# A change to a kernel

A Trainium2 kernel in raw Bass. Each change is traced through the code before it is run; then its result is given, and at the end why.

## The inputs

From the reference program:

~~~python
D_MODEL = 1024
BATCH = 1
SEQ = 512
DEPTH = 2
DEC_BATCH = 8
DEC_SEQ = 1
PAST_LEN = 2048
PAGE_SIZE = 128
N_A_LAYERS = DEPTH // 2
N_B_LAYERS = DEPTH - N_A_LAYERS
D_FF = 2816
HG_HEADS = 8
HG_DK = D_MODEL // HG_HEADS
HG_DV = D_MODEL // HG_HEADS
HG_CHUNK = 64
MLA_HEADS = 8
QK_NOPE = 128
QK_ROPE = 64
V_HEAD = 128
KV_RANK = 256
Q_RANK = 384
ROPE_THETA = 10000.0
Q_BLOCK = 128
EPS = 1e-6
SM_SCALE = (QK_NOPE + QK_ROPE) ** -0.5
kernel_name = 'hgrn2_mla_yoco_macaron_step'
_drawn_inputs = setup_inputs
def setup_inputs(seed: int = 0) -> dict:
    key = jax.random.key(seed)
    ks = iter(jax.random.split(key, 40))
    D = D_MODEL
    n_pages = PAST_LEN // PAGE_SIZE
    n_pool = (DEC_BATCH * n_pages * 5) // 4
    def nrm(shape, scale):
        return scale * jax.random.normal(next(ks), shape, jnp.float32)
    def gain(shape):
        return 1.0 + nrm(shape, 0.02)
    page_table = jax.random.permutation(next(ks), n_pool)[: DEC_BATCH * n_pages]
    page_table = page_table.reshape(DEC_BATCH, n_pages).astype(jnp.int32)
    return {
        'x_prompt': nrm((BATCH, SEQ, D), 1.0),
        'x_sample': nrm((DEC_BATCH, DEC_SEQ, D), 1.0),
        'c_prompt': nrm((BATCH, D), 1.0),
        'c_sample': nrm((DEC_BATCH, D), 1.0),
        'state_hgrn': nrm((N_A_LAYERS, DEC_BATCH, HG_HEADS, HG_DK, HG_DV), 0.5),
        'cache_ckv': nrm((n_pool, PAGE_SIZE, KV_RANK), 1.0),
        'cache_krope': nrm((n_pool, PAGE_SIZE, QK_ROPE), 1.0),
        'page_table': page_table,
        'w_ada': nrm((DEPTH, D, 9 * D), 0.5 * D ** -0.5),
        'b_ada': nrm((DEPTH, 9 * D), 0.02),
        'g_norm': gain((DEPTH, 3, D)),
        'w_ffn_gu': nrm((DEPTH, 2, D, 2 * D_FF), D ** -0.5),
        'w_ffn_down': nrm((DEPTH, 2, D_FF, D), D_FF ** -0.5),
        'hg_w_in': nrm((N_A_LAYERS, D, 4 * D), D ** -0.5),
        'hg_lb': nrm((N_A_LAYERS + 1, D), 0.5),
        'hg_g_out': gain((N_A_LAYERS, D)),
        'hg_w_out': nrm((N_A_LAYERS, D, D), D ** -0.5),
        'kv_w_ada': nrm((D, 2 * D), 0.5 * D ** -0.5),
        'kv_b_ada': nrm((2 * D,), 0.02),
        'kv_g_norm': gain((D,)),
        'kv_w_down': nrm((D, KV_RANK + QK_ROPE), D ** -0.5),
        'kv_g_latent': gain((KV_RANK,)),
        'kv_w_uk': nrm((KV_RANK, MLA_HEADS, QK_NOPE), KV_RANK ** -0.5),
        'kv_w_uv': nrm((KV_RANK, MLA_HEADS, V_HEAD), KV_RANK ** -0.5),
        'q_w_down': nrm((N_B_LAYERS, D, Q_RANK), D ** -0.5),
        'q_g_norm': gain((N_B_LAYERS, Q_RANK)),
        'q_w_up': nrm((N_B_LAYERS, Q_RANK, MLA_HEADS, QK_NOPE + QK_ROPE), Q_RANK ** -0.5),
        'attn_w_out': nrm((N_B_LAYERS, MLA_HEADS * V_HEAD, D), (MLA_HEADS * V_HEAD) ** -0.5),
        'g_final': gain((D,)),
    }
def setup_inputs(seed=0):
    import zlib
    import numpy as np
    out = dict(_drawn_inputs(seed))
    spreads = {}
    factors = {'cache_ckv': 5.157,
     'cache_krope': 8.0,
     'g_norm': 3.114,
     'hg_g_out': 8.0,
     'kv_g_norm': 8.438,
     'kv_g_latent': 8.012,
     'q_g_norm': 8.0,
     'g_final': 2.732,
     'kv_b_ada': 2.759}
    for name, (base, spread) in spreads.items():
        noise = np.random.default_rng([zlib.crc32(name.encode()), seed]).standard_normal(out[name].shape)
        drawn = base * np.exp(spread * noise) if base else spread * noise
        out[name] = __import__('jax').numpy.asarray(drawn.astype(out[name].dtype))
    for name, factor in factors.items():
        out[name] = (out[name] * factor).astype(out[name].dtype)
    return out
~~~

## The kernel

This version passes the check below. Parts that the changes do not touch are left out, as marked.

~~~python
from contextlib import ExitStack, contextmanager
import concourse.bass as bass
from concourse import mybir
F32 = mybir.dt.float32
F32R = mybir.dt.float32r
U32 = mybir.dt.uint32
I32 = mybir.dt.int32
ALU = mybir.AluOpType
ACT = mybir.ActivationFunctionType
AX_X = mybir.AxisListType.X
P = 128
D = 1024
KD = D // P
NP = 512
NS = 8
NT = NP + NS
HT = NT // 2
NX = NT + 2
HIDDEN = (slice(0, HT), slice(HT, NT))
# ... lines 20 to 24 left out
H = 8
# ... lines 26 to 36 left out
RAW = 4
AHEAD = 2
SLOT = 2048
LAND = 64
ADA_K = 2
ADA_S = KD // ADA_K
# ... lines 43 to 45 left out
C_L0, C_KV, C_L1 = 0, 72, 88
NMOD = 160
V_NORM, V_FINAL, V_KVN, V_LAT, V_Q, V_HG, V_LB = 0, 48, 56, 64, 66, 69, 77
NVEC = 93
# ... lines 50 to 53 left out
ADA_FIRST = 2
LATE = 26
ADA_ROUNDS = {(0, 0): (3, 2), (0, 1): (3, 2), (1, 0): (3, 0), (1, 1): (0, 0)}
def _stream():
    def ffn(l, j):
        out = []
# ... lines 60 to 67 stand in the diff
class Tally:
    def __init__(self):
        self.n, self.per, self.i = {}, {}, None
    def add(self, key, by=1):
        self.n[key] = self.n.get(key, 0) + by
    def at(self, key, extra=0, times=1):
        v = self.n.get(key, 0) * times + extra
        if self.i is not None and self.per.get(key, 0):
            return self.i * (self.per[key] * times) + v
        return v
# ... lines 78 to 82 left out
    def loop(self, eng, count, per):
        before = dict(self.n)
# ... lines 85 to 88 left out
        for k in list(self.n):
            step = self.n[k] - before.get(k, 0)
# ... lines 91 to 115 stand in the diff
def build(nc, a, y_prompt, y_sample, st_prompt, st_sample, ckv_prompt, kr_prompt, ckv_sample, kr_sample):
    ctx = ExitStack()
    with ctx:
        at = [(nc.sbuf_base + 63) // 64 * 64]
# ... lines 120 to 136 left out
        def sem(name):
            return ctx.enter_context(nc.semaphore(name))
        x = place("x", [P, KD, NT])
        hn = at[0]
        hn_hi = place("hn_hi", [P, KD, NX], F32R)
        hn_lo = place("hn_lo", [P, KD, NX], F32R)
# ... lines 143 to 146 left out
        bias = place("bias", [P, NMOD])
        vec = place("vec", [P, NVEC])
# ... lines 149 to 156 left out
        ones = place("ones", [P, P])
        eps = place("eps", [P, 1])
# ... lines 159 to 168 left out
        idx = place("idx", [P, NS], I32)
# ... lines 170 to 183 left out
        sq = place("sq", [P, 2, NT])
        root = place("root", [P, NT])
        rstd = place("rstd", [P, NT])
        tn = place("tn", [P, 2, NT])
        ar = at[0] = scr + 16704
        end = nc.sbuf_usable_end
# ... lines 190 to 201 left out
        (og, gg, qs, fg, kk, vv), e3 = group(
            ar, ("og", [P, H, NT], F32), ("gg", [P, H, NT], F32), ("qs", [P, 2, NT], F32), ("fg", [P, 2, NT], F32),
            ("kk", [P, 2, NT], F32), ("vv", [P, 2, NT], F32))
        (sgs, s1), e19 = group(scr, ("sgs", [P, 2, NT], F32), ("s1", [P, NT], F32))
        sgx, s2 = sgs[:, 0, :], sgs[:, 1, :]
        (attn, vn, kn_n, tot), e4 = group(
# ... lines 208 to 214 stand in the diff
            after_hnb, ("z", [P, QK, NT], F32), ("zr", [P, NT], F32), ("nat", [P, 2, KV + ROPE], F32))
# ... lines 216 to 247 left out
        pair = [ps[:, 2 * b:2 * b + 2, 0:HT] for b in range(3)]
        def two(ap):
            return ap.rearrange("p (h n) -> p h n", h=2)
# ... lines 251 to 257 left out
        slot_used = sem("slot_multiplied")
# ... lines 259 to 268 left out
        chain = sem("vector_step")
# ... lines 270 to 273 left out
        sq_done = sem("squares_made")
        stats_done = sem("squares_summed")
        root_done = sem("root_taken")
        x_root_s = sem("sample_root_taken")
        amod_done = sem("modulation_ready")
# ... lines 279 to 285 stand in the diff
        up_read = sem("up_chunk_read")
        hid_done = sem("hidden_chunk_split")
        res_done = sem("residual_chunk_multiplied")
        x_upd = sem("x_chunk_updated")
# ... lines 290 to 294 left out
        i_read = sem("i_chunk_read")
        q_ready = sem("recurrent_query_ready")
        v_ready = sem("recurrent_value_ready")
        g_ready = sem("recurrent_gate_ready")
        g_read = sem("g_chunk_read")
        fk_done = sem("forget_and_key_made")
        att_done = [sem(f"att_bank_multiplied{j}") for j in range(2)]
        att_read = [sem(f"att_bank_read{j}") for j in range(2)]
# ... lines 303 to 361 left out
        ada_v = [a["w_ada"][l].rearrange("(k p) n -> p k n", p=P) for l in range(2)]
        kvada_v = a["kv_w_ada"].rearrange("(k p) n -> p k n", p=P)
# ... lines 364 to 367 left out
        hgo_v = a["hg_w_out"][0].rearrange("(k p) n -> p k n", p=P)
# ... lines 369 to 379 left out
        def _(sp):
# ... lines 381 to 389 left out
            def columns(view, col, width, k0=0, kn=KD):
                h = (kn + 1) // 2
                def loads(w):
                    d = w[:, 0:kn * width].rearrange("p (k n) -> p k n", k=kn)
                    return [(d[:, 0:h, :], view[:, k0:k0 + h, bass.ds(col, width)]),
                            (d[:, h:kn, :], view[:, k0 + h:k0 + kn, bass.ds(col, width)])]
                return slot(loads)
# ... lines 397 to 401 left out
            def ada(view, col, s):
                columns(view, col, D, ADA_K * s, ADA_K)
# ... lines 404 to 424 left out
            def hgrn_project(h, g0):
                def loads(w):
                    d = w.rearrange("p (k g n) -> p k g n", k=KD, g=2)
                    return [(d[:, :, g, :], hg_v[:, :, g0 + g, bass.ds(h * P, P)]) for g in range(2)]
                slot(loads)
# ... lines 430 to 432 left out
            ffn(0, 0, ada_v[0], ADA_FIRST * D)
            for g in range(2):
# ... lines 435 to 452 stand in the diff
                             kvd_v[:, :, KV:KV + ROPE]) for s in range(2)])
            ffn(1, 0, ada_v[1], 6 * D)
# ... lines 455 to 563 left out
        def _(pe):
            T = Tally()
            def split():
                T.add("lo")
                pe.wait_ge(split_done, T.at("lo"))
            def slabs(kn, width):
                b = T.n.get("slot", 0) % RAW
                return (w_hi[:, b, 0:kn * width].rearrange("p (k n) -> p k n", k=kn),
                        w_lo[b][:, 0:kn * width].rearrange("p (k n) -> p k n", k=kn))
# ... lines 573 to 579 left out
            def tile(m, halves, wh, wl, xh, xl, start, stop):
                for t in range(2):
                    mm = passes(m, t, halves[t], wh, wl, xh, xl, start, stop)
                return mm
            def chunk(m, halves, hi, lo, col, xh, xl, kn):
                for k in range(kn):
                    mm = tile(m, halves, hi[:, k, col:col + P], lo[:, k, col:col + P], xh[:, k, :], xl[:, k, :],
                              k == 0, k == kn - 1)
                return mm
# ... lines 589 to 607 left out
            def ada_comb():
                pe.wait_ge(rows_copied, T.at("ada"))
                if T.n.get("comb", 0) or T.i is not None:
                    pe.wait_ge(mods_added, T.at("comb"))
                for j in range(2):
                    mm = pe.transpose(ps[:, 7, j * P:(j + 1) * P], rows[:, j * P:(j + 1) * P], ident)
                mm.then_inc(comb_done, 1)
                T.add("comb")
# ... lines 616 to 632 left out
            def fresh_pair(hi, lo, xh, xl, stats, released=None):
# ... lines 634 to 654 left out
                ends = []
                for m in range(2):
                    c = slice(m * P, (m + 1) * P)
                    for k in range(KD):
# ... lines 659 to 672 stand in the diff
                pe.wait_ge(gate_read, T.at("up", 1))
                if first:
                    pe.wait_ge(x_upd, T.at("res", 1))
# ... lines 676 to 715 left out
            def ffn(l, j, xh, xl, hid, stats=True):
                due = False
                for half, mn in ((0, MFA), (1, MFB)):
# ... lines 719 to 737 left out
                    T.add("hid", mn)
# ... lines 739 to 760 stand in the diff
                    pe.wait_ge(att_read[b], T.at(f"att{b}", 1))
                    T.add("att")
                    T.add(f"att{b}")
                    return ps[:, 4 + b, :], att_done[b]
                for kind, j, n in events:
# ... lines 766 to 772 left out
                    elif kind == "tiles":
                        for idx in range(j, j + n):
                            c, k = divmod(idx, KD)
                            hi, lo = slabs(KD, 2 * P)
                            if k == 0:
# ... lines 778 to 787 left out
                                else:
                                    pe.wait_ge(f_read, T.at("proj", 1))
                            col = (c % 2) * P
                            mm = tile(c % 2, NORMED, hi[:, k, col:col + P], lo[:, k, col:col + P], hn_hi[:, k, :],
                                      hn_lo[:, k, :], k == 0, k == 7)
                            if k == 7:
                                mm.then_inc(slot_used if c % 2 else proj_mid, 1)
                                if c % 2:
# ... lines 796 to 807 stand in the diff
                        pe.wait_ge(fk_done, T.at("head", 1))
                        pe.wait_ge(q_ready, T.at("head", 1))
                        for c in range(4):
                            mm = pe.transpose(out[:, c * P:(c + 1) * P], vv[:, q, c * P:(c + 1) * P], ident)
                        mm.then_inc(done, 1)
# ... lines 813 to 840 left out
                    elif kind == "out":
# ... lines 842 to 849 left out
                        mm.then_inc(done, 1)
                    elif kind == "outs":
                        out, done = att()
                        pe.wait_ge(ss_done, T.at("head", 3, 2))
# ... lines 854 to 880 stand in the diff
            pe.transpose(ps[:, 5, 0:NVEC], vrow[:], ident[0:NVEC, 0:NVEC])
            pe.transpose(ps[:, 5, 128:128 + C_L1], brow0[:], ident[0:C_L1, 0:C_L1])
# ... lines 883 to 895 left out
            for _ in range(ADA_FIRST):
                for s in range(ADA_S):
                    ada(s)
# ... lines 899 to 912 stand in the diff
            pe.wait_ge(x_upd, T.at("res", 1))
            z_end, slot_end = fresh_pair(hi, lo, hn_hi, hn_lo, True, (x_upd, T.at("res", 2)))
            z_end.then_inc(z_done, 1)
            slot_end.then_inc(slot_used, 1)
# ... lines 917 to 1143 left out
                    mm = pe.matmul(o, wl, ol_hi[:, r, :, h], start=False, stop=(r == 1))
# ... lines 1145 to 1151 stand in the diff
                s, n = (slice(t * P, (t + 1) * P), P) if t < 4 else (slice(NP, NT), NS)
# ... lines 1153 to 1171 left out
        def _(act):
# ... lines 1173 to 1186 left out
            def ada(slab):
                split_hi()
                if slab == ADA_S - 1:
                    act.wait_ge(slot_used, T.at("slot", 1))
                    if T.n.get("ada", 0) or T.i is not None:
                        act.wait_ge(comb_done, T.at("ada"))
                    act.activation(rows[:], ps[:, 6, 0:ADA_W], ACT.Copy).then_inc(rows_copied, 1)
                    T.add("ada")
                T.add("slot")
# ... lines 1196 to 1206 left out
            def x_square(c, wait=None):
                if wait is not None:
                    act.wait_ge(*wait)
                if c >= 2:
                    act.wait_ge(xsq_added, T.at("xn", c - 1, KD - 1))
                act.activation(sq[:, c % 2, :], x[:, c, :], ACT.Square).then_inc(xsq_done, 1)
            def updated(c):
                return x_upd, T.at("res", 3 + c)
# ... lines 1215 to 1220 left out
            def scaled(c, xh):
                if c == 0:
                    act.wait_ge(amod_done, T.at("norm", 1))
                    T.add("norm")
                act.activation(xh[:, c, 0:NP], x[:, c, 0:NP], ACT.Copy, scale=amod[:, c, 0:1]).then_inc(aff_done, 1)
# ... lines 1226 to 1255 left out
            def out_projection(xh):
                for c in range(0, KD, 2):
                    split_hi()
                    T.add("slot")
                    for n in (c, c + 1):
# ... lines 1261 to 1266 stand in the diff
                    T.add("att")
                    T.add(f"att{b}")
                    return ps[:, 4 + b, :], att_done[b], T.at(f"att{b}"), att_read[b]
                for kind, j, n in events:
                    if kind in ("tiles", "fresh"):
                        if j in (0, LATE) or n == 16:
                            split_hi()
                        for c in range(4):
# ... lines 1275 to 1290 left out
                            else:
                                act.wait_ge(g_read, T.at("proj", 1))
                                act.wait_ge(q_ready, T.at("proj", 1))
                                hn = 0 if h is None else h + 1
                                act.activation(sgx.unsqueeze(1), gg[:, bass.ds(hn, 1), :], ACT.Sigmoid, bias=bcol[:, 4:5]
# ... lines 1296 to 1305 stand in the diff
                        act.activation(vn[:].rearrange("p c k -> p (c k)"), src, ACT.Copy).then_inc(read, 1)
                    elif kind == "kt":
                        src, done, count, read = att()
                        act.wait_ge(done, count)
                        act.activation(kn_n[:].rearrange("p c k -> p (c k)"), src, ACT.Copy).then_inc(read, 1)
                    elif kind == "outer":
                        src, done, count, read = att()
# ... lines 1313 to 1317 left out
                        mm.then_inc(read, 1)
                    elif kind == "out":
                        src, done, count, read = att()
                        act.wait_ge(done, count)
                        act.activation(og[:, bass.ds(h, 1), 0:NP], src.unsqueeze(1), ACT.Copy).then_inc(read, 1)
# ... lines 1323 to 1355 stand in the diff
            for _ in range(AHEAD):
                split_hi()
# ... lines 1358 to 1361 left out
            act.activation(vec[:], ps[:, 5, 0:NVEC], ACT.Copy).then_inc(start_c, 1)
# ... lines 1363 to 1371 left out
            for c in range(KD):
                x_square(c, (x_placed, KD + 1))
# ... lines 1374 to 1386 stand in the diff
                act.activation(dst, dst, ACT.Identity, bias=bcol[:, n % 3:n % 3 + 1]).then_inc(z_ready, 1)
            split_hi()
# ... lines 1389 to 1416 left out
            def att():
                b = T.n.get("att", 0) % 2
                T.add("att")
                T.add(f"att{b}")
                return ps[:, 4 + b, :], att_done[b], T.at(f"att{b}"), att_read[b]
# ... lines 1422 to 1509 left out
        def _(dve):
            T = Tally()
            def link(ins):
                ins.then_inc(chain, 1)
                T.add("chain")
                dve.wait_ge(chain, T.at("chain"))
# ... lines 1516 to 1540 left out
            def ada_slot():
                split_lo()
                T.add("slot")
            def split_act(src, hi, lo, done=None):
                link(dve.tensor_copy(hi, src))
                ins = dve.tensor_tensor(lo, src, hi, ALU.subtract)
                if done is not None:
                    ins.then_inc(done, 1)
# ... lines 1549 to 1556 left out
            def make_gate(base, factor):
                dve.wait_ge(mods_added, T.at("comb"))
                if T.n.get("res", 0):
                    dve.wait_ge(x_upd, T.at("res", 2, 2))
                link(dve.tensor_scalar(gate[:], mods[:, base:base + KD, :].rearrange("p c s -> p (c s)"), factor, None,
                                       ALU.mult))
# ... lines 1563 to 1572 left out
            def scaled(c, xh, xl):
                dve.wait_ge(aff_done, T.at("hn", c + 1))
                dve.scalar_tensor_tensor(xl[:, c, 0:NP], x[:, c, 0:NP], amod[:, c, 0:1], xh[:, c, 0:NP], ALU.mult,
                                         ALU.subtract).then_inc(hn_done, 1)
# ... lines 1577 to 1582 left out
            def norm(xh, xl):
                T.add("xn")
                dve.wait_ge(x_root_s, T.at("xn"))
                link(dve.reciprocal(rs8[:], root8[:]))
                samples(xh, xl)
                dve.wait_ge(x_root, T.at("xn"))
                dve.reciprocal(rstd[:, 0:NP], root[:, 0:NP])
                link(dve.memset(rstd[:, NP:NT], 1.0))
            def column(n, m):
                return dve.tensor_copy(bcol[:, n:n + 1], ps[:, 2 * m + 1, HT:HT + 1])
            def hidden(m, hid, col=None, fresh=None):
# ... lines 1594 to 1607 left out
                dve.tensor_tensor(two(hf[:]), pair[1], two(rstd[:]), ALU.mult).then_inc(up_read, 1)
                dve.wait_ge(up_read, T.at("up", 2))
                dve.wait_ge(silu_done, T.at("up", 1))
                link(dve.scalar_tensor_tensor(hf[:], hf[:], bcol[:, 2 + b:3 + b], sg[:, b, :], ALU.add, ALU.mult))
# ... lines 1612 to 1620 stand in the diff
                g0 = gate[:, bass.ds(c * SEQS, 1)]
                link(dve.tensor_tensor(t9[:, m, 0:NS], pair[m][:, 1, HT - NS:HT], gate[:, bass.ds(c * SEQS + 1, NS)],
# ... lines 1623 to 1628 left out
            def prepared(c, xh, xl):
                add_square(c)
                if xh is not None:
                    scaled(c, xh, xl)
# ... lines 1633 to 1647 left out
            def ffn(l, j, gate_base, hid, fresh=None, following=None, col=0):
                due = None
                for half, mn in ((0, MFA), (1, MFB)):
# ... lines 1651 to 1665 left out
                    else:
                        modulation(*following)
# ... lines 1668 to 1673 stand in the diff
                xh, xl = following[2:]
# ... lines 1675 to 1684 left out
            def hgrn_step(events, q, h, hnext, ada_col=None):
                def att():
                    b = T.n.get("att", 0) % 2
                    T.add("att")
                    T.add(f"att{b}")
                    return ps[:, 4 + b, :], att_done[b], T.at(f"att{b}"), att_read[b]
                for kind, j, n in events:
                    if kind in ("tiles", "fresh"):
# ... lines 1693 to 1721 left out
                    elif kind == "finish":
# ... lines 1723 to 1726 left out
                        elif j == 1:
# ... lines 1728 to 1730 left out
                            dve.tensor_scalar(kk[:, 1 - q, :], s2, ub, None, ALU.mult).then_inc(fk_done, 1)
                        else:
                            dve.wait_ge(act_part, T.at("proj", 2, 2))
                            g = gg[:, bass.ds(hnext, 1), :]
# ... lines 1735 to 1744 stand in the diff
                        src, done, count, read = att()
                        dve.wait_ge(done, count)
# ... lines 1747 to 1779 left out
                    elif kind == "outer":
# ... lines 1781 to 1783 left out
                        if j == 0:
                            dve.wait_ge(ss_in[q], T.at(f"head{q}", 16, 16))
                        for b in range(4):
                            t = 4 * j + b
                            ins = dve.scalar_tensor_tensor(ss[:, q, t, :], ss[:, q, t, :], fg[:, q, NP + t:NP + t + 1],
                                                           kvo[:, b, :], ALU.mult, ALU.add)
# ... lines 1790 to 1813 stand in the diff
                link(dve.reciprocal(tn[:, 1, :], root[:]))
# ... lines 1815 to 1818 left out
            dve.sem_inc(up_read, 1)
# ... lines 1820 to 1849 left out
            for c in range(KD):
                if c < KD - 1:
                    add_square(c)
# ... lines 1853 to 1866 stand in the diff
                    dve.wait_ge(z_done, 1 + 2 * (n // 3))
                else:
                    dve.wait_ge(slot_used, T.at("slot", 1))
# ... lines 1870 to 1908 left out
            def att():
                b = T.n.get("att", 0) % 2
                T.add("att")
                T.add(f"att{b}")
                return ps[:, 4 + b, :], att_done[b], T.at(f"att{b}"), att_read[b]
# ... lines 1914 to 2057 left out
_OUTS = [(1, NP, D), (NS, 1, D), (1, 1, H, P, P), (1, NS, H, P, P), (1, NP, KV), (1, NP, ROPE), (NS, 1, KV),
# ... lines 2059 to 2095 left out
    outs = [nc.dram_tensor(f"out_{i}", s, _mybir.dt.float32, kind="ExternalOutput").ap() for i, s in enumerate(_OUTS)]
# ... lines 2097 to 2099 left out
~~~

## The check

Each version is built for the chip and then run in the instruction-level simulator with its race detector on. The run must end, and the outputs must be finite and agree with the reference within bounds. A version can fail by a data race, a semaphore race, a deadlock, NaN or inf, wrong values, a read of memory that it has not written, or a refusal by the build. The simulator fills memory that was never written with NaN and refuses most reads of bytes that still belong to an earlier tile.

## Change 1, to the kernel above

~~~diff
--- before.py
+++ after.py
@@ -60,8 +60,8 @@
         for mn, rounds in zip((MFA, MFB), ADA_ROUNDS[l, j]):
             out += [SLOT, 0] * (ADA_S * rounds) + [SLOT] * (mn - ADA_S * rounds) + [mn // 2 * 256] * 8
         return out
-    hgrn = [SLOT, 0, 0, SLOT, 0, 0] + [SLOT, 0, SLOT, 0] * 7 + [0] * 2
-    return ([0] * (ADA_S * ADA_FIRST) + ffn(0, 0) + hgrn + [SLOT] * 4 + ffn(0, 1) + [SLOT, KD * P] + ffn(1, 0)
+    hgrn = [SLOT, 0, 0, SLOT, 0, 0] + [SLOT, 0, SLOT, 0] * 8
+    return ([0] * (ADA_S * ADA_FIRST) + ffn(0, 0) + hgrn + [SLOT] * 2 + ffn(0, 1) + [SLOT, KD * P] + ffn(1, 0)
             + [SLOT, KD * P] + [QK * 384, RK * 256, RK * 256] * 4 + [RK * D] + [SLOT] * 4 + ffn(1, 1))
 STREAM = _stream()
 SLOTS = len(STREAM)
@@ -91,25 +91,26 @@
             assert step == per.get(k, 0), (k, step, per.get(k, 0))
             self.n[k] = before.get(k, 0) + count * step
         self.per = {}
-def hgrn_events(project, slab=None):
-    t = (lambda a, n: [("tiles", a, n)]) if project else (lambda a, n: [])
-    ada = (lambda j: [("ada", slab + j, 0)]) if slab is not None else (lambda j: [])
-    comb = (lambda j: [("comb", j, 0)]) if slab == ADA_S - 2 else (lambda j: [])
+def hgrn_events(slab, normed=True):
+    t = lambda a, n: [("tiles", a, n)]
     g = lambda kind, j=0: [(kind, j, 0)]
-    fin = (lambda c: [("finish", c, 0)]) if project else (lambda c: [])
-    return (g("vt") + t(0, 3) + g("level", 0) + t(3, 3) + g("level", 1) + t(6, 3) + g("level", 2) + fin(0) + t(9, 3)
-            + g("level", 3) + t(12, 2) + g("outer", 0) + t(14, 2) + ada(0) + g("level", 4) + fin(1) + t(16, 2)
-            + g("level", 5) + t(18, 2) + g("outer", 1) + t(20, 2) + g("level", 6) + t(22, 2) + g("level", 7)
-            + t(24, 2) + g("kt") + t(26, 2) + g("state") + t(28, 2) + g("out") + t(30, 2) + ada(1)
-            + g("outs") + comb(0) + fin(3))
+    ada = lambda j: g("ada", slab + j)
+    norm = lambda kind: g(kind) if normed else []
+    comb = g("comb") if slab == ADA_S - 2 else []
+    return (g("vt") + t(0, 3) + g("level", 0) + t(3, 3) + g("level", 1) + t(6, 3) + g("level", 2) + g("finish", 0)
+            + t(9, 3) + g("level", 3) + t(12, 2) + g("outer", 0) + t(14, 2) + ada(0) + g("level", 4) + g("finish", 1)
+            + norm("square") + t(16, 2) + g("level", 5) + t(18, 2) + g("outer", 1) + t(20, 2) + g("level", 6) + t(22, 2)
+            + norm("stat") + g("level", 7) + t(24, 2) + g("outs", normed) + g("kt") + t(26, 2) + g("state") + norm("invert")
+            + t(28, 2) + g("out") + t(30, 2) + ada(1) + comb + g("finish", 3) + norm("apply") + g("end"))
 def last_events():
-    events, out, h = hgrn_events(False), [], 0
-    for e in events:
-        out.append(e)
-        if e[0] in ("level", "outer") and h < H - 1:
-            out.append(("norm", h, 0))
-            h += 1
-    return out + [("norm", n, 0) for n in range(h, H + 1)]
+    t = lambda a, n: [("first_out", a, n)]
+    g = lambda kind, j=0: [(kind, j, 0)]
+    return (g("vt") + t(0, 2) + g("level", 0) + t(2, 2) + g("level", 1) + t(4, 2) + g("level", 2) + t(6, 2)
+            + g("level", 3) + t(8, 2) + g("outer", 0) + t(10, 2) + g("level", 4) + g("square", 1) + t(12, 2) + g("level", 5)
+            + t(14, 2) + g("ada", 2) + g("outer", 1) + t(16, 2) + g("level", 6) + t(18, 2) + g("stat") + g("level", 7)
+            + g("outs", True) + t(20, 2) + g("kt") + t(22, 2) + g("state") + g("invert") + g("out") + g("apply")
+            + t(24, 2) + g("end") + g("square", 2) + t(26, 2) + g("stat") + g("stats") + g("invert") + g("apply", 2) + t(28, 4)
+            + g("ada", 3) + g("comb"))
 def project_events():
     return [("fresh", 0, 16), ("finish", 0, 0), ("ada", 0, 0), ("ada", 1, 0), ("finish", 1, 0), ("tiles", 16, 16),
             ("ada", 2, 0), ("ada", 3, 0), ("comb", 0, 0), ("finish", 3, 0)]
@@ -208,7 +209,6 @@
             scr + 8448, ("attn", [P, NP], F32), ("vn", [P, 4, P], F32), ("kn_n", [P, 4, P], F32),
             ("tot", [P, NP], F32))
         (o_hi, o_lo), _ = group(ar, ("o_hi", [P, H, NT], F32R), ("o_lo", [P, H, NT], F32R))
-        norm_root, norm_t = [kk[:, 0, :], vv[:, 0, :]], [qs[:, 0, :], fg[:, 0, :]]
         (ss,), e5 = group(lat, ("ss", [P, 2, NS, P], F32))
         (kvo, st), e6 = group(e5, ("kvo", [P, 4, P], F32), ("st", [P, 4, P], F32))
         (z, zr, nat), e7 = group(
@@ -279,7 +279,11 @@
         aff_done = sem("modulated_chunk")
         hn_done = sem("hn_chunk_split")
         hs_done = sem("hn_samples_split")
+        head_sq = sem("head_squared")
+        head_root = sem("head_root_taken")
+        head_root_s = sem("head_sample_root_taken")
         head_hi = sem("head_normed")
+        o_part = sem("out_chunk_multiplied")
         silu_done = sem("gate_silu_taken")
         gate_done = sem("gate_chunk_multiplied")
         gate_read = sem("gate_chunk_read")
@@ -435,18 +439,17 @@
                 hgrn_project(0, 2 * g)
                 ada(ada_v[0], 7 * D, 2 * g)
                 ada(ada_v[0], 7 * D, 2 * g + 1)
-            for n, (view, col) in enumerate(((ada_v[0], 8 * D), (kvada_v, 0), (kvada_v, D))):
-                for q in range(2):
-                    for g in range(2):
-                        hgrn_project(2 * n + q + 1, 2 * g)
-                        ada(view, col, 2 * q + g)
+            turns = [(ada_v[0], 8 * D), (kvada_v, 0), (kvada_v, D), (ada_v[1], 0)]
+            for h in range(1, H):
+                for g in range(2):
+                    hgrn_project(h, 2 * g)
+                    view, col = turns[(h - 1) // 2]
+                    ada(view, col, 2 * ((h - 1) % 2) + g)
             for g in range(2):
-                hgrn_project(7, 2 * g)
-                ada(ada_v[1], 0, g)
-            for s in range(2, ADA_S):
-                ada(ada_v[1], 0, s)
-            for m in range(4):
-                columns(hgo_v, m * 256, 256)
+                columns(hgo_v, g * 512, 512, 0, 4)
+                ada(ada_v[1], 0, 2 + g)
+            for g in range(2):
+                columns(hgo_v, g * 512, 512, 4, 4)
             ffn(0, 1, ada_v[1], D)
             columns(kvd_v, 0, 256)
             slot(lambda w: [(w[:, 0:KD * P].rearrange("p (k n) -> p k n", k=KD)[:, :, s * ROPE:(s + 1) * ROPE],
@@ -659,14 +662,6 @@
                         mm = passes(m, 1, NORMED[1], hi[:, k, c], lo[:, k, c], xh[:, k, :], xl[:, k, :], k == 0, k == KD - 1)
                     ends.append(mm)
                 return ends
-            def out_pair(hi, lo, xh, xl):
-                for k in range(KD):
-                    pe.wait_ge(head_hi, k + 1)
-                    ends = []
-                    for m in range(2):
-                        c = slice(m * P, (m + 1) * P)
-                        ends.append(tile(m, HIDDEN, hi[:, k, c], lo[:, k, c], xh[:, k, :], xl[:, k, :], k == 0, k == KD - 1))
-                return ends
             def hidden(xh, xl, fresh=False, combine=False, first=False, stats=True):
                 hi, lo = slabs(KD, 2 * P)
                 split()
@@ -739,22 +734,39 @@
                     down(mn // 2, hid)
                 if due:
                     ada_comb()
-            def out_projection(xh, xl, fresh):
+            def out_projection(xh, xl):
                 for s in range(4):
                     hi, lo = slabs(KD, 256)
                     split()
-                    if fresh and s == 0:
-                        pe.wait_ge(x_upd, T.at("res", 2))
-                        ends = out_pair(hi, lo, xh, xl)
                     for m in range(2):
-                        if fresh and s == 0:
-                            mm = ends[m]
-                        else:
-                            pe.wait_ge(x_upd, T.at("res", m + 1))
-                            mm = chunk(m, HIDDEN, hi, lo, m * P, xh, xl, KD)
-                        mm.then_inc(slot_used if m else res_done, 1)
+                        pe.wait_ge(x_upd, T.at("res", m + 1))
+                        chunk(m, HIDDEN, hi, lo, m * P, xh, xl, KD).then_inc(slot_used if m else res_done, 1)
                     T.add("slot")
                     T.add("res", 2)
+            def out_tile(c, k, k0):
+                hi, lo = slabs(4, 512)
+                if k == k0:
+                    if c % 4 == 0:
+                        split()
+                    pe.wait_ge(x_upd, T.at("res", c + 1))
+                col = (c % 4) * P
+                mm = tile(c % 2, HIDDEN, hi[:, k - k0, col:col + P], lo[:, k - k0, col:col + P], o_hi[:, k, :], o_lo[:, k, :],
+                          k == k0, k == k0 + 3)
+                if k == k0 + 3:
+                    mm.then_inc(slot_used if c % 4 == 3 else o_part, 1)
+                    if c % 4 == 3:
+                        T.add("slot")
+            def second_out():
+                for c in range(2):
+                    for k in range(4, 7):
+                        out_tile(c, k, 4)
+                pe.wait_ge(head_hi, H)
+                for c in range(2):
+                    out_tile(c, 7, 4)
+                for c in range(2, KD):
+                    for k in range(4, KD):
+                        out_tile(c, k, 4)
+                T.add("res", KD)
             def hgrn_step(events, q, first):
                 def att():
                     b = T.n.get("att", 0) % 2
@@ -796,12 +808,29 @@
                                     T.add("slot")
                                 if c == 3:
                                     T.add("proj")
-                    elif kind == "norm":
-                        hgrn_norm(j)
+                    elif kind == "first_out":
+                        for idx in range(j, j + n):
+                            c, k = divmod(idx, 4)
+                            if idx == 0:
+                                pe.wait_ge(i_read, T.at("proj"))
+                                pe.wait_ge(head_hi, 4)
+                            if idx == 4:
+                                pe.wait_ge(g_read, T.at("proj"))
+                            out_tile(c, k, 0)
+                            if idx == 31:
+                                T.add("res", KD)
                     elif kind == "ada":
                         ada(j)
                     elif kind == "comb":
                         ada_comb()
+                    elif kind == "stat":
+                        pe.wait_ge(head_sq, T.at("ns", 1))
+                        out, done = att()
+                        pe.matmul(out, ones[:], s1[:, 0:NP], start=True, stop=True).then_inc(done, 1)
+                        T.add("ns")
+                    elif kind == "stats":
+                        out, done = att()
+                        pe.matmul(out[:, 0:NS], ones[:], s1[:, NP:NT], start=True, stop=True).then_inc(done, 1)
                     elif kind == "vt":
                         out, done = att()
                         pe.wait_ge(v_ready, T.at("head", 1))
@@ -854,27 +883,11 @@
                         for b in range(NS):
                             mm = pe.matmul(out[:, b:b + 1], ss[:, q, b, :], qs[:, q, NP + b:NP + b + 1],
                                            start=True, stop=True)
+                        if j:
+                            mm = pe.matmul(out[:, NS:2 * NS], ones[:], s1[:, NP:NT], start=True, stop=True)
                         mm.then_inc(done, 1)
+                    elif kind == "end":
                         T.add("head")
-            def hgrn_norm(h):
-                if h == H:
-                    pe.wait_ge(root_done, T.at("root"))
-                    return
-                pe.wait_ge(sq_done, T.at("sq", 1))
-                if h == 0:
-                    pe.wait_ge(i_read, T.at("proj"))
-                    pe.wait_ge(g_read, T.at("proj"))
-                if h >= 2:
-                    pe.wait_ge(root_done, T.at("root", -1))
-                for t in range(2):
-                    mm = pe.matmul(pair[h % 2][:, t, :], ones[:], sq[:, h % 2, t * HT:(t + 1) * HT], start=True, stop=True)
-                mm.then_inc(stats_done, 1)
-                T.add("sq")
-                T.add("root")
-                if h < 2:
-                    ada(2 + h)
-                if h == 1:
-                    ada_comb()
             pe.wait_ge(s_in, 16 * 13)
             for c in range(KD):
                 pe.transpose(ps[:, 4, c * SEQS:(c + 1) * SEQS], cr[:, c * P:(c + 1) * P], ident[0:SEQS, 0:SEQS])
@@ -899,14 +912,14 @@
                 ada_comb()
             ffn(0, 0, hn_hi, hn_lo, hidden_a)
             hgrn_step(project_events(), 1, True)
-            per = {"slot": 8, "lo": 4, "ada": 1, "comb": 1, "proj": 2, "att": 30, "att0": 15, "att1": 15, "level": 16,
-                   "head": 2}
+            hgrn_step(hgrn_events(0, False), 0, False)
+            per = {"slot": 8, "lo": 4, "ada": 1, "comb": 1, "proj": 2, "att": 32, "att0": 16, "att1": 16, "level": 16,
+                   "head": 2, "ns": 2}
             with T.loop(pe, 3, per):
-                for q in range(2):
-                    hgrn_step(hgrn_events(True, 2 * q), q, False)
-            hgrn_step(hgrn_events(True, 0), 0, False)
+                for q in (1, 0):
+                    hgrn_step(hgrn_events(2 * q), q, False)
             hgrn_step(last_events(), 1, False)
-            out_projection(o_hi, o_lo, True)
+            second_out()
             ffn(0, 1, hn_hi, hn_lo, hidden_a)
             hi, lo = slabs(KD, 256)
             split()
@@ -1145,7 +1158,7 @@
             mm.then_inc(slot_used, 1)
             T.add("slot")
             pe.wait_ge(os_split, 1)
-            out_projection(hn_hi, hn_lo, False)
+            out_projection(hn_hi, hn_lo)
             ffn(1, 1, hnb_hi, hnb_lo, hidden_b)
             def turn_y(w):
                 half, t = divmod(w, 5)
@@ -1261,6 +1274,14 @@
                         x_square(n, updated(n))
                         scaled(n, xh)
                 T.add("res", KD)
+            def second_out(xh):
+                for c in range(KD):
+                    if c % 4 == 0:
+                        split_hi()
+                        T.add("slot")
+                    x_square(c, updated(c))
+                    scaled(c, xh)
+                T.add("res", KD)
             def hgrn_step(events, q, h):
                 def att():
                     b = T.n.get("att", 0) % 2
@@ -1296,10 +1317,36 @@
                                                ).then_inc(act_part, 1)
                                 T.add("slot")
                                 T.add("proj")
-                    elif kind == "norm":
-                        hgrn_norm(j)
+                    elif kind == "first_out":
+                        if j in (0, 24):
+                            split_hi()
+                        if j in (14, 28):
+                            T.add("slot")
+                        if j == 28:
+                            T.add("res", KD)
                     elif kind == "ada":
                         ada(j)
+                    elif kind == "square":
+                        act.wait_ge(fk_done, T.at("proj", 0 if j else 1))
+                        if j == 2:
+                            act.wait_ge(head_hi, H - 1)
+                            for b in range(2):
+                                act.wait_ge(att_read[b], T.at(f"att{b}", 1))
+                        act.activation(s1[:].unsqueeze(1), og[:, bass.ds(h if j == 2 else h - 1, 1), :], ACT.Square
+                                       ).then_inc(head_sq, 1)
+                        T.add("ns")
+                    elif kind == "stat":
+                        src, done, count, read = att()
+                        act.wait_ge(done, count)
+                        act.activation(s2[:, 0:NP], src, ACT.Sqrt, scale=1.0 / P, bias=eps[:, 0:1]).then_inc(read, 1)
+                        b0 = (T.n["att"] - 1) % 2
+                        act.wait_ge(read, T.at(f"att{b0}", 1))
+                        act.sem_inc(head_root, 1)
+                    elif kind == "stats":
+                        src, done, count, read = att()
+                        act.wait_ge(done, count)
+                        act.activation(s2[:, NP:NT], src[:, 0:NS], ACT.Sqrt, scale=1.0 / P, bias=eps[:, 0:1]
+                                       ).then_inc(head_root_s, 1)
                     elif kind == "vt":
                         src, done, count, read = att()
                         act.wait_ge(done, count)
@@ -1323,33 +1370,17 @@
                     elif kind == "outs":
                         src, done, count, read = att()
                         act.wait_ge(done, count)
+                        if j:
+                            act.activation(s2[:, NP:NT], src[:, NS:2 * NS], ACT.Sqrt, scale=1.0 / P, bias=eps[:, 0:1]
+                                           ).then_inc(head_root_s, 1)
                         act.activation(og[:, bass.ds(h, 1), NP:NT], src[:, 0:NS].unsqueeze(1), ACT.Copy).then_inc(read, 1)
                         b0 = (T.n["att"] - 1) % 2
                         act.wait_ge(read, T.at(f"att{b0}", 1))
                         act.sem_inc(outs_read, 1)
+                    elif kind == "end":
                         T.add("head")
                     elif kind in ("level", "state"):
                         att()
-            def hgrn_norm(h):
-                if h in (0, H - 1):
-                    act.wait_ge(att_read[0], T.at("att0", 1))
-                    act.wait_ge(att_read[1], T.at("att1", 1))
-                if h == 0:
-                    act.wait_ge(g_ready, T.at("proj"))
-                if h < H:
-                    if h >= 2:
-                        act.wait_ge(stats_done, T.at("sq", -1))
-                    act.activation(sq[:, h % 2, :], og[:, h, :], ACT.Square).then_inc(sq_done, 1)
-                    T.add("sq")
-                if h >= 1:
-                    g = h - 1
-                    act.wait_ge(stats_done, T.at("sq", 0 if h == H else -1))
-                    if g >= 2:
-                        act.wait_ge(head_hi, g - 1)
-                    act.activation(two(norm_root[g % 2]), pair[g % 2], ACT.Sqrt, scale=1.0 / P, bias=eps[:, 0:1]
-                                   ).then_inc(root_done, 1)
-                if h < 2:
-                    ada(2 + h)
             act.sem_inc(gate_read, 1)
             for j in range(2):
                 act.sem_inc(att_read[j], 1)
@@ -1374,13 +1405,13 @@
                 scaled(c, hn_hi)
             ffn(0, 0, hn_hi)
             hgrn_step(project_events(), 1, None)
-            per = {"slot": 8, "split": 8, "ada": 1, "proj": 2, "att": 30, "att0": 15, "att1": 15, "head": 2}
+            hgrn_step(hgrn_events(0, False), 0, 0)
+            per = {"slot": 8, "split": 8, "ada": 1, "proj": 2, "att": 32, "att0": 16, "att1": 16, "head": 2, "ns": 2}
             with T.loop(act, 3, per) as i:
-                for q in range(2):
-                    hgrn_step(hgrn_events(True, 2 * q), q, i * 2 + q)
-            hgrn_step(hgrn_events(True, 0), 0, 6)
+                for q in (1, 0):
+                    hgrn_step(hgrn_events(2 * q), q, i * 2 + (2 - q))
             hgrn_step(last_events(), 1, 7)
-            out_projection(hn_hi)
+            second_out(hn_hi)
             ffn(0, 1, hn_hi)
             def biased(n, dst):
                 act.wait_ge(z_read, n + 1)
@@ -1612,9 +1643,12 @@
                 split_act(hf[:], hi, lo, hid_done)
                 T.add("up")
                 T.add("slot")
-            def residual(c, m):
-                if m == 0:
-                    dve.wait_ge(res_done, T.at("res", 1))
+            def residual(c, m, done=None):
+                if done is not None:
+                    dve.wait_ge(*done)
+                elif m == 0:
+                    T.add("even")
+                    dve.wait_ge(res_done, T.at("even"))
                 else:
                     dve.wait_ge(slot_used, T.at("slot", 1))
                 xc = x[:, bass.ds(c, 1), :]
@@ -1668,6 +1702,27 @@
                         down(True, *following[2:])
                 if due is not None:
                     add_mods(due)
+            def out_chunk(c):
+                if c % 4 < 3:
+                    T.add("part")
+                    residual(c, c % 2, (o_part, T.n["part"]))
+                else:
+                    residual(c, 1)
+                    T.add("slot")
+                if c == KD - 1:
+                    T.add("res", KD // 2)
+            def second_out(*following):
+                modulation(*following)
+                xh, xl = following[2:]
+                for c in range(KD):
+                    if c % 4 == 0:
+                        split_lo()
+                    out_chunk(c)
+                    if c % 2 == 0:
+                        if c:
+                            prepared(c - 1, xh, xl)
+                        prepared(c, xh, xl)
+                scaled(KD - 1, xh, xl)
             def out_projection(gate_base, *following):
                 make_gate(gate_base, 1.0)
                 modulation(*following)
@@ -1735,10 +1790,33 @@
                             dve.scalar_tensor_tensor(g, g, bcol[:, 4:5], sgx.unsqueeze(1), ALU.add, ALU.mult
                                                      ).then_inc(g_ready, 1)
                             T.add("proj")
-                    elif kind == "norm":
-                        hgrn_norm(j)
+                    elif kind == "first_out":
+                        if j == 0:
+                            make_gate(C_L0 + 40, 1.0)
+                        if j in (6, 10):
+                            split_lo(int(j == 10))
+                        elif j == 24:
+                            split_lo()
+                        for c in range(KD):
+                            if j <= 4 * c + 3 < j + n:
+                                out_chunk(c)
                     elif kind == "ada":
                         ada_slot()
+                    elif kind in ("stat", "stats"):
+                        att()
+                    elif kind == "invert":
+                        dve.wait_ge(head_root, T.at("ns", 1))
+                        dve.reciprocal(s2[:, 0:NP], s2[:, 0:NP])
+                    elif kind == "apply":
+                        n = h if j == 2 else h - 1
+                        dve.wait_ge(head_root_s, T.at("ns", 1))
+                        link(dve.reciprocal(s2[:, NP:NT], s2[:, NP:NT]))
+                        head = bass.ds(n, 1)
+                        link(dve.tensor_tensor(s1[:].unsqueeze(1), og[:, head, :], s2.unsqueeze(1), ALU.mult))
+                        link(dve.scalar_tensor_tensor(s1[:].unsqueeze(1), s1[:].unsqueeze(1), vec[:, bass.ds(n + V_HG, 1)],
+                                                      gg[:, head, :], ALU.mult, ALU.mult))
+                        split_act(s1[:].unsqueeze(1), o_hi[:, head, :], o_lo[:, head, :], head_hi)
+                        T.add("ns")
                     elif kind == "comb":
                         add_mods(ada_col)
                     elif kind == "level":
@@ -1790,24 +1868,9 @@
                         ins.then_inc(ss_done, 1)
                     elif kind in ("vt", "kt", "out", "outs"):
                         att()
-                        if kind == "outs":
-                            T.add("head")
-                            T.add(f"head{q}")
-            def hgrn_norm(h):
-                if h < 2:
-                    ada_slot()
-                if h >= 1:
-                    g = h - 1
-                    dve.wait_ge(root_done, T.at("root", g + 1))
-                    link(dve.reciprocal(rstd[:], norm_root[g % 2]))
-                    link(dve.tensor_tensor(norm_t[0], og[:, g, :], rstd[:], ALU.mult))
-                    link(dve.scalar_tensor_tensor(norm_t[1], norm_t[0], vec[:, V_HG + g:V_HG + g + 1],
-                                                  gg[:, g, :], ALU.mult, ALU.mult))
-                    split_act(norm_t[1], o_hi[:, g, :], o_lo[:, g, :], head_hi)
-                if h == 1:
-                    add_mods(C_L1)
-                if h == H:
-                    T.add("root", H)
+                    elif kind == "end":
+                        T.add("head")
+                        T.add(f"head{q}")
             def small_norm(chunks, n, gain, hi, lo):
                 dve.wait_ge(root_done, T.at("root", 1))
                 T.add("root")
@@ -1853,14 +1916,14 @@
                 scaled(c, hn_hi, hn_lo)
             ffn(0, 0, C_L0 + 16, hidden_a, (hn_hi, hn_lo), (C_L0 + 24, V_NORM + 8, hn_hi, hn_lo), C_L0 + 8 * ADA_FIRST)
             hgrn_step(project_events(), 1, None, 0, C_L0 + 56)
-            per = {"slot": 8, "split": 8, "hi": 4, "comb": 1, "proj": 2, "att": 30, "att0": 15, "att1": 15, "head": 2,
-                   "head0": 1, "head1": 1, "chain": 24}
+            hgrn_step(hgrn_events(0, False), 0, 0, 1)
+            per = {"slot": 8, "split": 8, "hi": 4, "comb": 1, "proj": 2, "att": 32, "att0": 16, "att1": 16, "head": 2,
+                   "head0": 1, "head1": 1, "ns": 2, "chain": 32}
             with T.loop(dve, 3, per) as i:
-                for q in range(2):
-                    hgrn_step(hgrn_events(True, 2 * q), q, i * 2 + q, i * 2 + (q + 1), i * 8 + (C_L0 + 64))
-            hgrn_step(hgrn_events(True, 0), 0, 6, 7)
-            hgrn_step(last_events(), 1, 7, None)
-            out_projection(C_L0 + 40, C_L0 + 48, V_NORM + 16, hn_hi, hn_lo)
+                for q in (1, 0):
+                    hgrn_step(hgrn_events(2 * q), q, i * 2 + (2 - q), i * 2 + (3 - q), i * 8 + (C_L0 + 64))
+            hgrn_step(last_events(), 1, 7, None, C_L1)
+            second_out(C_L0 + 48, V_NORM + 16, hn_hi, hn_lo)
             ffn(0, 1, C_L0 + 64, hidden_a, (hn_hi, hn_lo), (C_KV, V_KVN, hn_hi, hn_lo), C_L1 + 8)
             def latent(n, dst, m):
                 if m == 0 and n in (0, 3):
~~~

### Trace

1. Hunks in order.
   - Stream: the hgrn list gains two entries and the out-projection loses two.
   - `hgrn_events`/`last_events`: new events `square`, `stat`, `stats`, `invert`, `apply`, `first_out`, `end`; `outs` moves before `kt`.
   - `norm_root` and `norm_t` are removed. New semaphores are `head_sq`, `head_root`, `head_root_s`, `o_part`.
   - sp: `hg_w_out` now loads as [4 k, 512] slots interleaved with the adas.
   - PE: `out_tile`, `second_out`, `first_out`, `stat`, `stats`; these touch banks 0-3 (pairs) and 4-5 (`att`), and `res`, `slot`, `ns`.
   - ACT: `square`, `stat`, `stats`, `outs`, `second_out`; these touch `s1`, `s2`, `og`, `att_read`.
   - DVE: `out_chunk`, `invert`, `apply`; these touch `s1`, `s2`, `o_hi`, `o_lo`.
   - The loops start after a peeled head 0 and run q in (1, 0).

2. Does the stream still match the loads? The old hgrn list has 6+28+2 entries, plus four slots, giving 40. The new one has 6+32, plus two, also 40. For h=1..7 the loads are project, ada, project, ada; then hgo, ada, hgo, ada; then hgo, hgo. That is `[SLOT, 0, SLOT, 0] * 8 + [SLOT] * 2`. A [4, 512] slot holds 2048 elements, equal to `SLOT`. The stream is consistent.

3. Do heads and slabs line up? Head 0 uses slabs 0,1 while projecting head 1. The loop with q=1, i=0 is head `i*2+(2-q)` = 1, slabs 2,3, with comb at column `C_L0+64`; q=0 is head 2. At i=2 the heads are 5 and 6, and comb goes to 16+64=80, inside KV. The last step finishes `ada_v[1]` column 0 and combines at `C_L1`. These agree with `turns`.

4. Do the loop constants hold? A normed step has vt, 8 levels, 2 outers, stat, outs, kt, state, out: 16 atts, so 32 per trip with 16 on each bank. `apply` adds three direct links and one in `split_act`, so chain rises from 24 to 32. `ns` is 2 on every queue. The `assert step == per.get(k, 0)` is met by the visible counts.

5. Are `s1` and `s2` overwritten early? `square` waits `fk_done`, whose DVE instruction is the last printed `finish(1)` read of `s2`. The previous `apply` also reads `s1`. By outer 0, PE needs the `att_read` of an earlier level, issued by DVE after that `apply`, and PE's completion is what ACT waits on in `outer`. For head 7, `act.wait_ge(head_hi, H - 1)` covers seven applies. The scratch is protected.

6. Is `og` read before its copies land? `out` now follows `outs`, and its ACT write releases a bank. PE reuses that bank only after `att_read`, and DVE passes later levels before `fk_done`, so the next `square` is ordered. `square(2)` waits both `att_read` counts explicitly. ACT's own order is not relied on.

7. Does overlaying `o_hi` and `o_lo` on `og` and `gg` lose data? All start at `ar` with 16640 bytes each, so head n covers itself. `link(dve.tensor_tensor(s1...` reads `og`, then the linked multiply reads `gg`, and only then does `split_act` write. ACT's square precedes through `head_sq`, PE stat and `head_root`. Nothing live is lost.

8. Are the residual counters balanced? PE waits `x_upd >= res+c+1`; the DVE count `T.at("res", 2, 2)` and ACT's `3 + c` show two initial credits. Each pass adds 8 on PE and ACT, 4 (doubled) on DVE. `o_part` advances by six per pass, for c%4<3, and chunk 3 or 7 uses `slot_used`. In `last_events` chunk 3 ends at idx 15, in event (14,2), just before ada 2; chunk 7 ends at idx 31, before ada 3. Both passes balance.

9. Is the reciprocal count met? `head_root_s` gets seven increments from `outs` for steps 1 to 7 and one from `stats`. DVE's last `apply` has ns=7 and waits 8. `head_root` likewise reaches 8. These waits end.

10. Does every `att()` use return its bank? PE's helper prints `pe.wait_ge(att_read[b], T.at(f"att{b}", 1))`, and ACT initialises each semaphore with `act.sem_inc(att_read[j], 1)`. So use n+1 of a bank needs 1 credit plus n reads; every use must increment.
    - `stat`: `.then_inc(read, 1)`, then the separate `head_root` increment. It returns the bank.
    - `outs`: the Sqrt signals `head_root_s`, and the following Copy has `.then_inc(read, 1)`. It returns the bank.
    - `stats`: ACT calls `att()`, waits `done`, and issues one Sqrt with `.then_inc(head_root_s, 1)`. No `read` increment follows.
    - DVE's branch is `elif kind in ("stat", "stats"): att()`, which only counts. PE's `stats` only increments `done`.

    The use is therefore counted on three queues and never released.

11. Which bank, and is it used again? Head 0 makes 15 uses, six normed heads make 96, a total of 111. The last step makes 16 up to `out` (127), then the second `stat` is index 127 (bank 1) and `stats` is index 128 (bank 0). Bank 0 has then been used 65 times, while `att_read[0]` can reach only 1+64 = 65. The next PE wait through this helper needs 65+1 = 66.

    Nothing after `stats` in `last_events` uses `att`. Later, ACT and DVE each define a top-level `att()` continuing the same Tally, with ACT and DVE returning `att_done[b], T.at(f"att{b}"), att_read[b]`. The matching PE lines of the attention phase are left out, but those protocols continue the same counts. Index 129 takes bank 1 and index 130 takes bank 0, so the second attention use would wait for 66 while the only missing increment belongs to a finished Sqrt.

12. Could other increments fill the gap? A read of bank 0 comes only after PE fills it, which is itself behind the wait; reads of bank 1 go to `att_read[1]`. No changed line adds a compensating `sem_inc`. PE would stop, and DVE would then wait on `att_done[0]`.

13. Weighing: stream, heads, scratch, residual and root counts close. The lone unbalanced count is the bank released by no one in `stats`; it does not depend on schedule. The one uncertainty is the hidden PE wait in the attention phase. The forecast is a hang at the first later reuse of bank 4's semaphore, before final outputs.

Verdict before the run: it deadlocks (chance of passing: 9 in 100).

### Result

The version deadlocked.

~~~text
DeadlockException: Deadlock detected!
simulate(): machine quiescent with 26 timeline(s) still parked — deadlock:
  core 0 I-11831: parked on SemWait { wait: SyncWait { sync_type: semaphore, id: 159, ant_name: Some("att_bank_read0"), wait_mode: sem_ge_imm, wait_value: Some(66), wait_reg: None }, receive_overhead_ns: 12 }
  core 0 I-1467: parked on SemWait { wait: SyncWait { sync_type: semaphore, id: 110, ant_name: Some("slot_multiplied"), wait_mode: sem_ge_imm, wait_value: Some(220), wait_reg: None }, receive_overhead_ns: 0 }
  core 0 I-16900: parked on SemWait { wait: SyncWait { sync_type: semaphore, id: 110, ant_name: Some("slot_multiplied"), wait_mode: sem_ge_imm, wait_value: Some(221), wait_reg: None }, receive_overhead_ns: 8 }
  core 0 I-1963: parked on SemWait { wait: SyncWait { sync_type: semaphore, id: 188, ant_name: Some("head_values_split"), wait_mode: sem_ge_imm, wait_value: Some(8), wait_reg: None }, receive_overhead_ns: 8 }
  core 0 I-20153: parked on SemWait { wait: SyncWait { sync_type: semaphore, id: 157, ant_name: Some("att_bank_multiplied0"), wait_mode: sem_ge_imm, wait_value: Some(66), wait_reg: None }, receive_overhead_ns: 7 }
[cut]
~~~

## Trying a fix

Steps 10 to 12 found this: `att_bank_read0` is parked on 66, the count step 11 derived, and `att_bank_multiplied0` also on 66; the message is cut. The `stats` Sqrt must release its bank and still signal `head_root_s`, as printed `stat` does for `head_root`. `stat` and `outs` already release theirs.

~~~diff
--- before.py
+++ after.py
@@ -1347,5 +1347,8 @@
                         act.wait_ge(done, count)
                         act.activation(s2[:, NP:NT], src[:, 0:NS], ACT.Sqrt, scale=1.0 / P, bias=eps[:, 0:1]
-                                       ).then_inc(head_root_s, 1)
+                                       ).then_inc(read, 1)
+                        b0 = (T.n["att"] - 1) % 2
+                        act.wait_ge(read, T.at(f"att{b0}", 1))
+                        act.sem_inc(head_root_s, 1)
                     elif kind == "vt":
                         src, done, count, read = att()
~~~

The Sqrt's completion now takes `att_read[0]` to 66, so the next use of the bank can start. ACT waits for that same 66 before raising `head_root_s` to 8, so the last `apply` still follows the write of `s2`. The remaining risk is in left-out attention code: 129 uses leave an odd bank parity, and a fixed bank there or a later race could have been hidden. The shared Tally makes that less likely. Chance of passing: 85 in 100.

The patched version passed the check.

The run confirms the missing release: bank 0 is reused and everything later completes, though the version was not run on a chip. The patch cures the fault. ACT now waits for its Sqrt before it raises `head_root_s`. That wait is needed: `act.sem_inc(head_root_s, 1)` alone does not mark the Sqrt's completion. DVE could instead release the bank after its `head_root_s` wait, in the last `apply` alone; that form was not run. The forecast's parity risk was a guess at left-out lines and did not appear.

## Why change 1 failed

The rule is that every counted use of a bank that is followed by another use of it must be matched by one increment of that bank's read semaphore, ordered after the use's last reader. It comes from the code, where PE's `att()` waits for the count plus one. Before the change the norms summed in `pair` and only waited on `att_read`, so they took no bank use. A chip would hang too: the Trainium skill on hangs lists an unsatisfiable semaphore wait as a cause.

The trace in hindsight. The forecast was right. Step 10 decided it by finding no `read` increment under `stats`, and step 11 gave the exact count on the right bank. Step 6 is incomplete: its `fk_done` argument does not cover `square` 1 in `last_events`, where no `finish` runs and `T.at("proj", 0)` is a count already reached in head 6's step before its `out`; there the order has to come through the bank waits of step 5. Step 7's "All start at `ar`" holds for the two groups, not for `gg` and `o_lo`, which are their second members; its conclusion stands. Neither bears on the hang. Step 11's account of the first later reuse rested on left-out attention lines; the parked waits on both the read and multiplied semaphores of bank 0 now settle it. Part of step 5's ordering of `s1` and `s2`, through the level reads, also rested on left-out lines. The patched version passes with the scratch layout untouched.

To carry over. When an added event takes a bank from a rotating pair, check that the bank's read semaphore is incremented once for that use, by its last reader or by something ordered after it, especially where the reader's one increment was spent on a new semaphore; count uses against credits through to the next reuse.
